# A change to a kernel

A Trainium2 kernel in raw Bass. Each change is traced through the code before it is run; then its result is given, and at the end why.

## The inputs

From the reference program:

~~~python
D_MODEL = 1024
BATCH = 1
SEQ = 256
DEPTH = 2
N_MIXERS = 2
N_ATTN_LAYERS = (DEPTH + 1) // 2
N_CONV_LAYERS = DEPTH // 2
N_HEADS = 8
QK_NOPE_DIM = 128
QK_ROPE_DIM = 64
QK_HEAD_DIM = QK_NOPE_DIM + QK_ROPE_DIM
V_HEAD_DIM = 128
Q_LORA_RANK = 768
KV_LORA_RANK = 256
ROPE_THETA = 10000.0
Q_BLOCK = 128
CONV_WIDTH = 31
CONV_DIM = D_MODEL
N_EXPERTS = 16
N_GROUPS = 4
EXPERTS_PER_GROUP = N_EXPERTS // N_GROUPS
TOP_K = 2
EXPERT_FF = 512
NORM_EPS = 1e-6
kernel_name = 'hybrid_mla_conformer_grouped_moe'
~~~

The reference program's inputs, by name, type and shape:

~~~text
x: float32 [1, 256, 1024]
c: float32 [1, 1024]
positions: int32 [1, 256]
ada_w: float32 [2, 1024, 6144]
ada_b: float32 [2, 6144]
norm1_g: float32 [2, 1024]
norm2_g: float32 [2, 1024]
mla_w_dqkv: float32 [1, 1024, 1088]
mla_q_norm_g: float32 [1, 768]
mla_w_uq: float32 [1, 768, 1536]
mla_kv_norm_g: float32 [1, 256]
mla_w_ukv: float32 [1, 256, 2048]
mla_qk_q_g: float32 [1, 192]
mla_qk_k_g: float32 [1, 192]
mla_w_o: float32 [1, 1024, 1024]
conv_pw1_w: float32 [1, 1024, 2048]
conv_pw1_b: float32 [1, 2048]
conv_dw_w: float32 [1, 31, 1024]
conv_dw_b: float32 [1, 1024]
conv_ln_g: float32 [1, 1024]
conv_ln_b: float32 [1, 1024]
conv_pw2_w: float32 [1, 1024, 1024]
conv_pw2_b: float32 [1, 1024]
router_w: float32 [1024, 16]
router_bias: float32 [16]
moe_w_gate: float32 [2, 16, 1024, 512]
moe_w_up: float32 [2, 16, 1024, 512]
moe_w_down: float32 [2, 16, 512, 1024]
~~~

## The kernel

This version passes the check below. Parts that the changes do not touch are left out, as marked.

~~~python
from contextlib import ExitStack
import concourse.bass as bass
from concourse import mybir
P = 128
D = 1024
T = 256
KD = D // P
NT = T // P
HEADS = 8
PAIRS = HEADS // 2
NOPE = 128
ROPE = 64
QK = NOPE + ROPE
VD = 128
QR = 768
# ... lines 16 to 29 left out
RING = 3
SLOT_F = KD * 576
PIECE = 2048
# ... lines 33 to 40 stand in the diff
                  ("gq_nope", 1), ("gk_nope", 1), ("gq_rope", 1), ("gk_rope", 1), ("inv_freq", 1),
                  ("pw1_b", 2 * KD), ("dw_b", KD), ("ln_g", KD), ("ln_b", KD), ("pw2_b", KD), ("c", KD),
                  ("dw_w", KD * TAPS), ("router_w", KD * E)):
# ... lines 44 to 48 left out
for _name, _n in (("ident", P), ("ones", P), ("before", P), ("causal", 3 * P), ("rot", P), ("iota", SLOTS),
                  ("hsel", HEADS * HEADS), ("kpesel", HEADS), ("psel", PAIRS * HEADS),
# ... lines 51 to 59 left out
F32R = mybir.dt.float32r
TWO_PI = 6.283185307179586
PI_A = 6.28125
# ... lines 63 to 80 stand in the diff
    with ctx:
        def sb(name, shape, dt=F32):
            return ctx.enter_context(nc.sbuf_tensor(name, shape, dt))
        def sem(name):
            return ctx.enter_context(nc.semaphore(name))
        PS = ctx.enter_context(nc.psum_tensor("ps", [P, 8, 512], F32))
        ring = [sb(f"ring{s}", [P, SLOT_F]) for s in range(RING)]
        piece_hi = [sb(f"piece_hi{s}", [P, PIECE], F32R) for s in range(PBUF)]
        piece_lo = [sb(f"piece_lo{s}", [P, PIECE], F32R) for s in range(PBUF)]
        RX = sb("acts_split", [P, 2 * KD * T], F32R)
        XT = sb("XT", [P, KD, T])
        hT = sb("hT", [P, KD, T])
        V = sb("vecs", [P, NVEC])
        C = sb("consts", [P, NCON])
        rb = sb("router_bias", [P, E])
        mods = sb("mods", [P, 2, 48])
        gsc = sb("norm_gain", [P, 4, KD])
        sc = sb("silu_c", [P, KD])
        rstd = sb("rstd", [P, 512])
# ... lines 100 to 105 stand in the diff
            for s in shape:
                n *= s
            v = (WORK if of is None else of)[:, at:at + n]
            if len(shape) == 2:
                v = v.rearrange("p (a b) -> p a b", b=shape[1])
            if len(shape) == 3:
                v = v.rearrange("p (a b c) -> p a b c", b=shape[1], c=shape[2])
            return v
        xh, xl = view(0, KD, T, of=RX), view(KD * T, KD, T, of=RX)
        sq = view(0, KD, T)
        sq_rope = view(2048, PAIRS, T)
# ... lines 117 to 131 stand in the diff
        attn_sm = view(2304, 2, 8)
        hgT = view(0, KD, SLOTS + P)
        yT = view(5120, KD, SLOTS + P)
        small = view(5120, 2048)
        wperm = view(7168, NT, SLOTS)
        ysl = view(0, SB, D)
        wpT = view(10240, SB, T)
        sg = view(11264, FF)
        act = view(11776, FF)
        yb = view(12288, D)
        perm = view(0, NT, SLOTS, of=piece_hi[PBUF - 1])
        hch, hcl = view(0, KD, P, of=RX), view(KD * P, KD, P, of=RX)
        aTh, aTl = view(2048, KF, P, of=RX), view(2560, KF, P, of=RX)
        htokh, htokl = view(0, NT, D, of=RX), view(2048, NT, D, of=RX)
        upad = view(2048, KD, PADL + T)
# ... lines 147 to 160 stand in the diff
            return C[0:rows, CC[name] + at:CC[name] + at + n]
        ident, ones = con_("ident"), con_("ones")
        LT = range(2)
# ... lines 164 to 167 left out
        landed = [[sem(f"landed{ph}_{s}") for s in range(RING)] for ph in range(4)]
        hi_ready, lo_ready, piece_used = sems("hi_ready lo_ready piece_used", 4)
        raw_used, pool_used = sems("raw_used pool_used", 2)
        ada_summed, ada_pooled = sems("ada_summed ada_pooled")
        silu_c, ada_done, ada_stored, mods_ready = sems("silu_c ada_done ada_stored mods_ready")
        dve_seq, pool_seq, eps_ready = sems("dve_seq pool_seq eps_ready")
        resid = sem("residual_updated")
        norm_sq, norm_sum, norm_root, norm_scaled, h_ready, xh_ready, xl_ready = sems(
            "norm_sq norm_sum norm_root norm_scaled h_ready xh_ready xl_ready")
        angles, tables = sems("rope_angles rope_tables")
# ... lines 178 to 188 left out
        ln_sum, ln_mean, ln_centred, ln_sq, ln_var, ln_root, ln_scaled, ln_silu = sems(
# ... lines 190 to 227 left out
        def mixer_piece(mx, n):
            (kind, i), j = pieces[mx][n]
            raw = piece_raw(kind, i, j)
            if raw.shape[2] == ROPE:
                raw = raw.unsqueeze(2).to_broadcast([P, KD, 2, ROPE])
                hi, lo = (x.rearrange("p k (a n) -> p k a n", n=ROPE) for x in piece_bufs(n, KD, P))
            else:
                hi, lo = piece_bufs(n, raw.shape[1], raw.shape[2])
            return raw, hi, lo, (kind, i), j
        def moe_piece(j, i, end=False):
# ... lines 238 to 245 left out
            hi, lo = (x[b // 2][:, at:at + PIECE // 2].rearrange("p (k n) -> p k n", n=512)
                      for x in (piece_hi, piece_lo))
            return raw, hi, lo
        def upto(j, i, less=0):
# ... lines 250 to 260 left out
        def after(j, n=1):
# ... lines 262 to 267 left out
        def _(sp):
            def wait_consumed(mx, n):
                ph = 2 * mx
                us = units[mx]
                if us[n][0] == "ada" and us[n][1] in POOL_ADA:
                    sp.wait_ge(pool_used[mx], sum(u[0] == "ada" and u[1] in POOL_ADA for u in us[:n + 1]))
                else:
                    sp.wait_ge(raw_used[mx], sum(not (u[0] == "ada" and u[1] in POOL_ADA) for u in us[:n + 1]))
            def mixer_units(mx):
# ... lines 277 to 279 left out
                for n, (kind, i) in enumerate(units[mx]):
# ... lines 281 to 283 left out
                    elif mx:
                        sp.wait_ge(lo_ready[1], upto((inner, 3), 4 * s + 3) if s < 2 else upto((inner, 4), 3))
                    if kind == "pw1":
                        src = pw1.rearrange("(k p) (h n) -> h p k n", p=P, h=2)[:, :, :, 256 * i:256 * i + 256]
                        for half in range(2):
                            sp.dma_start(unit_ap(kind, i)[:, :, 256 * half:256 * half + 256],
                                         src[half]).then_inc(landed[ph][s], 16)
                    else:
                        sp.dma_start(unit_ap(kind, i), unit_source(kind, i)).then_inc(landed[ph][s], 16)
            def expert_unit(l, e, i, half):
                src = expert_w[i][l].rearrange("e (k p) n -> e p k n", p=P)
                src = src[bass.ds(e, 1)].rearrange("e p k n -> (e p) k n") if not isinstance(e, int) else src[e]
# ... lines 296 to 299 left out
                sp.dma_start(dst[part], src[part]).then_inc(landed[2 * l + 1][i], 16)
            def moe_units(l):
# ... lines 302 to 308 left out
                def step(j, final=False):
# ... lines 310 to 314 left out
                    for i in range(3):
# ... lines 316 to 319 left out
                        for half in range(2):
                            sp.wait_ge(lo_ready[2 * l + 1], upto(j, 4 * i + 2 * half + 1))
# ... lines 322 to 335 left out
        def wait_unit(eng, mx, u):
            n = at_of[u]
            per = [2 if v[0] == "pw1" else 1 for v in units[mx]]
            count = sum(per[m] for m in range(n + 1) if m % RING == n % RING)
            eng.wait_ge(landed[2 * mx][n % RING], 16 * count)
        @block.tensor
        def _(pe):
            mm = nc.tensor.matmul
            tr = nc.tensor.transpose
            def mm3(dst, lhs, rhs, start, stop):
# ... lines 346 to 363 stand in the diff
                    for k in (2 * i, 2 * i + 1):
                        ins = mm(PS[:, 4, 0:T], ones, sq[:, k, :], start=(k == 0), stop=(k == KD - 1))
                ins.then_inc(norm_sum, 1)
# ... lines 367 to 375 left out
            def lat():
                for n in range(5):
                    hi, lo = piece_bufs(n, KD, 256 if n < 4 else P)
# ... lines 379 to 383 left out
                    for m in range(2 if n < 4 else 1):
                        for k in range(KD):
                            if n == 0 and m == 0:
                                pe.wait_ge(xl_ready, k // 2 + 1)
# ... lines 388 to 404 left out
                mm(PS[:, 6, 0:T], con_("rot"), ropetmp[:, 1, :], start=True, stop=True).then_inc(kpe_rot, 1)
            def kv_piece(half):
                n = 5 + half
                _, hi, lo, _, _ = mixer_piece(0, n)
# ... lines 409 to 429 left out
            def q_piece(i):
                n = 7 + i
                _, hi, lo, _, _ = mixer_piece(0, n)
# ... lines 433 to 443 left out
            def k_stats():
# ... lines 445 to 448 left out
                mm(PS[0:HEADS, 5, 0:T], con_("kpesel", HEADS), kpe_sq, start=False, stop=True).then_inc(k_sum, 1)
# ... lines 450 to 458 left out
            def q_stats():
                pe.wait_ge(item_stored, 19)
                pe.wait_ge(bc_used, PAIRS)
# ... lines 462 to 476 left out
            def attn_scores(h):
# ... lines 478 to 484 left out
                for qb, at, n in ((0, 0, P), (1, P, 2 * P)):
                    q = slice(qb * P, (qb + 1) * P)
                    mm(b[:, at:at + n], qn[:, h, q], kn[:, h, 0:n], start=True, stop=False)
                    ins = mm(b[:, at:at + n], qr[r, g, q], kr[r, g, 0:n], start=False, stop=True)
                ins.then_inc(s_done, 1)
            def attn_values(h):
# ... lines 491 to 502 left out
                b = PS[:, 5 + h % 2, :]
                mm(b[:, 0:T], vt[:, 0, h * VD:(h + 1) * VD], pt[:, 0:T], start=True, stop=False)
                mm(b[:, P:T], vt[:, 1, h * VD:(h + 1) * VD], pt[:, T:T + P], start=False,
# ... lines 506 to 511 stand in the diff
                        for k in range(KD):
                            if i == 0 and m == 0:
                                free(k)
                            ins = mm3(PS[:, i, m * T:(m + 1) * T],
                                      (hi[:, k, m * P:(m + 1) * P], lo[:, k, m * P:(m + 1) * P]),
                                      (xh[:, k, :], xl[:, k, :]), k == 0, k == KD - 1)
# ... lines 518 to 520 left out
            def mixer0():
                pe.wait_ge(con_in, 16)
                pe.wait_ge(vec_in, 16)
                norm_sums(0)
                for a in range(4):
# ... lines 526 to 545 stand in the diff
                pe.wait_ge(glu_ready, c + 1)
                if c >= 2:
                    pe.wait_ge(conv_ready, c // 2 * 2)
                for j in range(PE_TAPS):
                    ins = mm(PS[:, 5 + c % 2, 0:T], diag[:, c % 2, j, :], upad[:, c, j:j + T], start=(j == 0),
                             stop=(j == PE_TAPS - 1))
                ins.then_inc(conv_pe, 1)
            def mixer1():
                norm_sums(2)
                for n in range(8):
                    i, half = divmod(n, 2)
                    _, hi, lo, _, _ = mixer_piece(1, n)
# ... lines 558 to 561 left out
                    for m in range(2):
                        for k in range(KD):
                            if n == 0 and m == 0:
                                pe.wait_ge(xl_ready, 4 + k // 2 + 1)
                            ins = mm3(PS[:, b, m * T:(m + 1) * T],
                                      (hi[:, k, m * P:(m + 1) * P], lo[:, k, m * P:(m + 1) * P]),
                                      (xh[:, k, :], xl[:, k, :]), k == 0, k == KD - 1)
                    ins.then_inc(glu_done, 1)
                    pe.wait_ge(glu_done, n + 1)
                    pe.sem_inc(piece_used[2], 1)
# ... lines 572 to 581 stand in the diff
                ins.then_inc(ln_sum, 1)
                for k in range(KD):
                    pe.wait_ge(ln_sq, k // 2 + 1)
                    ins = mm(PS[:, 5, 0:T], ones, sq[:, k, :], start=(k == 0), stop=(k == KD - 1))
                ins.then_inc(ln_var, 1)
# ... lines 587 to 593 stand in the diff
                            pe.wait_ge(h_ready, 8 * n + k + 1)
                        ins = mm(PS[:, 0, t * E:(t + 1) * E], hT[:, k, t * P:(t + 1) * P],
                                 vcol("router_w", k * E, E), start=(k == 0), stop=(k == KD - 1))
                ins.then_inc(logits_done, 1)
                for i in range(4):
                    t, half = divmod(i, 2)
                    if i >= 2:
                        pe.wait_ge(htokl_ready, 4 * l + i - 1)
                    for j in range(4):
                        ins = tr(PS[:, 5 + i % 2, j * P:(j + 1) * P],
                                 hT[:, half * 4 + j, t * P:(t + 1) * P], ident)
                    ins.then_inc(htok_done, 1)
                pe.wait_ge(picks_ready, l + 1)
                picks = [small[:, 256 + t * E:256 + (t + 1) * E] for t in range(NT)]
                b = PS[:, 1, :]
                mm(b[:, 0:E], con_("before"), picks[0], start=True, stop=True)
                mm(b[:, E:2 * E], con_("before"), picks[1], start=True, stop=False)
                mm(b[:, E:2 * E], ones, picks[0], start=False, stop=True)
                for t in range(NT):
                    ins = mm(b[0:E, 64:64 + P], picks[t], ones, start=(t == 0), stop=(t == NT - 1))
# ... lines 614 to 619 left out
                mm(b[0:E, 65:66], con_("tri16", E, 0, E), n16, start=True, stop=True).then_inc(offs_done, 1)
# ... lines 621 to 625 left out
                for k in range(KD):
                    if k == 0:
                        pe.wait_ge(perm_ready, 2 * l + NT)
# ... lines 629 to 636 left out
                pe.wait_ge(wperm_ready, 2 * l + NT)
# ... lines 638 to 654 left out
                def gate_up(j, first, second=False):
# ... lines 656 to 658 left out
                    for i in range(8):
# ... lines 660 to 664 left out
                        _, hi, lo = moe_piece(j, i)
                        pe.wait_ge(lo_ready[ph], upto(j, i))
# ... lines 667 to 676 left out
                def down(j, of, end=False):
                    for i in range(4):
                        half, q = divmod(i, 2)
                        p = i if end else i + 8
                        _, hi, lo = moe_piece(j, p, end)
                        pe.wait_ge(lo_ready[ph], upto(j, p))
# ... lines 683 to 723 left out
        def _(act_e):
            A = nc.scalar.activation
# ... lines 726 to 732 left out
            A(sc[:], vcol("c", 0, KD), ACT.Silu).then_inc(silu_c, 1)
            def norm(n):
                for i in range(4):
# ... lines 736 to 741 left out
                    A(sq[:, 2 * i:2 * i + 2, :], XT[:, 2 * i:2 * i + 2, :], ACT.Square).then_inc(norm_sq, 1)
                act_e.wait_ge(norm_sum, n + 1)
                A(root[:, 0:T], PS[:, 4, 0:T], ACT.Sqrt, bias=eps[:, 0:1], scale=1.0 / D).then_inc(norm_root, 1)
# ... lines 745 to 757 stand in the diff
                if n >= PBUF:
                    act_e.wait_ge(piece_used[2 * mx], n - PBUF + 1)
                elif mx:
                    act_e.wait_ge(piece_used[1], upto((inner_blocks(act_e, 0), 4), 3))
                A(h, raw, ACT.Copy).then_inc(hi_ready[2 * mx], 1)
            def root_of(dst, src, n):
                return A(dst, src, ACT.Sqrt, bias=eps[0:dst.shape[0], 0:1], scale=1.0 / n)
            def two(b):
                return PS[:, b, :].rearrange("p (a t) -> p a t", t=T)
            def store_lat(n):
                act_e.wait_ge(item_done, n + 1)
                if n < 4:
                    A(latT[:, 2 * n:2 * n + 2, :], two(n), ACT.Copy)
                    A(sq[:, 2 * n:2 * n + 2, :], two(n), ACT.Square).then_inc(item_stored, 1)
                else:
                    A(latT[:, 8, :], PS[:, 4, 0:T], ACT.Copy)
                    A(kpe_sq, PS[:, 4, 0:T], ACT.Square).then_inc(item_stored, 1)
            def store_k(n, pair):
# ... lines 776 to 779 left out
                A(kn[:, ks, :], two(n % 4), ACT.Identity, scale=vcol("gk_nope"))
                A(sq[:, ks, :], two(n % 4), ACT.Square).then_inc(item_stored, 1)
            def store_v(n, t, half):
                act_e.wait_ge(item_done, n + 1)
                A(vt[:, t, half * 512:(half + 1) * 512], PS[:, n % 4, :], ACT.Copy).then_inc(item_stored, 1)
            def store_q(i):
# ... lines 786 to 790 left out
                dst, s, gain = ((qn[:, 2 * g:2 * g + 2, :], sq[:, 2 * g:2 * g + 2, :], "gq_nope") if i < 4 else
                                (qr[:, 2 * g:2 * g + 2, :], sq_rope[:, 2 * g:2 * g + 2, :], "gq_rope"))
                A(dst, two(n % 4), ACT.Identity, scale=vcol(gain))
# ... lines 794 to 800 stand in the diff
                    hi(0, n + 3)
                    store_lat(n)
                act_e.wait_ge(lat_sum, 1)
# ... lines 804 to 806 left out
                A(sin_t, sin_t, ACT.Sin).then_inc(tables, 1)
                A(cos_t, cos_t, ACT.Sin, bias=eps[:, 1:2], scale=-1.0).then_inc(tables, 1)
                for i in (3, 0, 1, 2):
                    act_e.wait_ge(lat_ready, {3: 1, 0: 2, 1: 3, 2: 4}[i])
                    A(xh[:, 2 * i:2 * i + 2, :], latT[:, 2 * i:2 * i + 2, :], ACT.Copy).then_inc(lath_ready, 1)
                n = 5
                for half in range(2):
# ... lines 814 to 816 left out
                    for t in range(NT):
# ... lines 818 to 821 left out
                root_of(root[0:HEADS, 0:T], PS[0:HEADS, 5, 0:T], QK).then_inc(k_root, 1)
# ... lines 823 to 828 left out
                root_of(root[0:HEADS, 0:T], PS[0:HEADS, 5, 0:T], QK).then_inc(q_root, 1)
                for h in range(HEADS):
# ... lines 831 to 834 left out
                    for i, (at, n) in enumerate(((0, P), (P, 2 * P))):
                        A(attn_p[:, h % 2, at:at + n], attn_s[:, h % 2, at:at + n], ACT.Exp,
# ... lines 837 to 840 left out
                    A(attn_pt[:, h % 2, :], PS[:, 2 + h % 2, 0:3 * P], ACT.Copy).then_inc(pt_stored, 1)
                    act_e.wait_ge(o_done, h + 1)
                    A(xh[:, h, :], PS[:, 5 + h % 2, 0:T], ACT.Copy).then_inc(oh_ready, 1)
                for n in range(13, 17):
# ... lines 845 to 851 stand in the diff
                    for n in (2 * i + 3, 2 * i + 4):
                        if n < 8:
                            hi(1, n)
                    act_e.wait_ge(glu_done, 2 * i + 2)
                    for a in range(2):
# ... lines 857 to 859 left out
                        A(sig[:, c % 4, :], PS[:, (2 * i + 1) % 4, a * T:(a + 1) * T], ACT.Sigmoid,
                          bias=vcol("pw1_b", KD + c)).then_inc(glu_sig, 1)
                act_e.wait_ge(ln_sum, 1)
                A(rstd[:, T:2 * T], PS[:, 4, 0:T], ACT.Copy, scale=1.0 / D).then_inc(ln_mean, 1)
                for i in range(4):
                    act_e.wait_ge(ln_centred, i + 1)
                    A(sq[:, 2 * i:2 * i + 2, :], cacc[:, 2 * i:2 * i + 2, :], ACT.Square).then_inc(ln_sq, 1)
                act_e.wait_ge(ln_var, 1)
                A(root[:, 0:T], PS[:, 5, 0:T], ACT.Sqrt, bias=eps[:, 0:1], scale=1.0 / D).then_inc(ln_root, 1)
                for k in range(KD):
# ... lines 870 to 876 stand in the diff
                ph = 2 * l + 1
                norm(ph)
                act_e.wait_ge(logits_done, l + 1)
                A(small[:, 0:2 * E], PS[:, 0, 0:2 * E], ACT.Sigmoid).then_inc(scores_ready, 1)
                for i in range(4):
                    t, half = divmod(i, 2)
                    act_e.wait_ge(htok_done, 4 * l + i + 1)
                    A(htokh[:, t, half * 512:(half + 1) * 512], PS[:, 5 + i % 2, :],
                      ACT.Copy).then_inc(htokh_ready, 1)
                def hi_m(j, i, end=False):
                    raw, h, _ = moe_piece(j, i, end)
# ... lines 888 to 893 left out
                    else:
                        act_e.wait_ge(piece_used[ph], upto(j, i, 2 * PBUF))
                    A(h, raw, ACT.Copy).then_inc(hi_ready[ph], 1)
                for i in range(4):
                    hi_m((None, 1), i)
                for k in range(KD):
                    act_e.wait_ge(gather_done, 8 * l + k + 1)
                    A(hgT[:, k, 0:SLOTS], PS[:, (5, 6, 4, 0)[k % 4], :], ACT.Copy).then_inc(gather_stored, 1)
                act_e.wait_ge(table_ready, l + 1)
                inner = inner_blocks(act_e, l)
                def slot_in(j):
                    s0 = block_slot(act_e, l, j)
                    A(hch, hgT[:, :, bass.ds(s0, P)], ACT.Copy).then_inc(hch_ready[l], 1)
                def y_out(j):
                    act_e.wait_ge(ytt_done[l], nth(j, 2, -1))
                    s0 = block_slot(act_e, l, j)
                    A(yT[:, 0:4, bass.ds(s0, P)], PS[:, 5, :].rearrange("p (m c) -> p m c", c=P),
                      ACT.Copy).then_inc(yta_stored[l], 1)
                def act_high(j):
                    act_e.wait_ge(att_done[l], nth(j))
                    for half in range(2):
                        A(aTh[:, 2 * half:2 * half + 2, :],
                          PS[:, 2, 256 * half:256 * half + 256].rearrange("p (m c) -> p m c", c=P),
                          ACT.Copy).then_inc(ath_ready[l], 1)
                def y_store(j, half, piece):
                    act_e.wait_ge(piece_used[ph], piece)
                    A(yb[:, 512 * half:512 * half + 512], PS[:, 3 + half, :], ACT.Copy).then_inc(y_stored[l], 1)
                def silu(j):
                    act_e.wait_ge(piece_used[ph], upto(j, 3))
                    A(sg, PS[:, 0, :], ACT.Silu).then_inc(silu_done[l], 1)
# ... lines 924 to 926 left out
                def step(j, second=False, last=False):
# ... lines 928 to 941 left out
                    if not last:
                        act_e.wait_ge(piece_used[ph], upto(j, 7))
# ... lines 944 to 955 left out
                act_e.wait_ge(piece_used[ph], upto(one, 7))
# ... lines 957 to 967 left out
                for half in range(2):
                    y_store(final, half, upto(after(final), 2 * half + 1))
                y_out(final)
                for i in range(8):
                    s, half = divmod(i, 2)
                    act_e.wait_ge(ysl_done, 8 * l + i + 1)
                    A(ysl[:, s, half * 512:(half + 1) * 512], PS[:, 5 + i % 2, :],
                      ACT.Copy).then_inc(ysl_stored, 1)
# ... lines 976 to 980 left out
        def _(pool):
# ... lines 982 to 987 left out
                pool.wait_ge(pool_seq, seq[0])
            def ada(mx, a):
# ... lines 990 to 1000 stand in the diff
                    if k < KD - 1:
                        step(nc.gpsimd.tensor_tensor(acc, acc, tmp, ALU.add))
                nc.gpsimd.tensor_tensor(acc, acc, tmp, ALU.add).then_inc(ada_pooled, 1)
                pool.wait_ge(ada_pooled, n + 1)
# ... lines 1005 to 1011 stand in the diff
            for c in range(KD):
                if c >= 2:
                    pool.wait_ge(conv_pe, c - 1)
                for j in range(PE_TAPS):
                    ins = nc.gpsimd.tensor_scalar(diag[:, c % 2, j, :], ident, vcol("dw_w", c * TAPS + j), 1.0,
# ... lines 1017 to 1023 stand in the diff
            v = nc.vector
            seq = [0]
            def tick(ins):
                seq[0] += 1
                ins.then_inc(dve_seq, 1)
            def step(ins):
                tick(ins)
# ... lines 1031 to 1047 stand in the diff
                    ins = v.scalar_tensor_tensor(out=acc, in0=w[:, k, :], scalar=sc[:, k:k + 1], in1=acc,
                                                 op0=ALU.mult, op1=ALU.add)
                    if k < KD - 1:
                        step(ins)
# ... lines 1052 to 1066 stand in the diff
            def norm(n):
                dve.wait_ge(norm_root, n + 1)
                step(v.reciprocal(rstd[:, 0:T], root[:, 0:T]))
                for i in range(4):
                    ks = slice(2 * i, 2 * i + 2)
                    v.tensor_tensor(hT[:, ks, :], XT[:, ks, :], bc(rstd[:, 0:T].unsqueeze(1), [P, 2, T]),
                                    ALU.mult).then_inc(norm_scaled, 1)
            def split_x(src, his, base, signal, order=(0, 1, 2, 3)):
                for n, i in enumerate(order):
                    dve.wait_ge(his, base + n + 1)
                    ks = slice(2 * i, 2 * i + 2)
                    v.tensor_tensor(xl[:, ks, :], src[:, ks, :], xh[:, ks, :].bitcast(F32),
                                    ALU.subtract).then_inc(signal, 1)
            def lo(mx, n):
                raw, h, l_, u, j = mixer_piece(mx, n)
                dve.wait_ge(hi_ready[2 * mx], n + 1)
                v.tensor_tensor(l_, raw, h.bitcast(F32), ALU.subtract).then_inc(lo_ready[2 * mx], 1)
                if j == pieces_of(u) - 1:
                    dve.wait_ge(lo_ready[2 * mx], n + 1)
                    dve.sem_inc(raw_used[mx], 1)
            def residual(bank, k, gate):
                at = (k % 2) * T
                return v.scalar_tensor_tensor(out=XT[:, k, :], in0=PS[:, bank, at:at + T], scalar=gate,
                                              in1=XT[:, k, :], op0=ALU.mult, op1=ALU.add)
            def rope_tables():
                dve.wait_ge(pos_in, 16)
                dve.wait_ge(vec_in, 16)
                ang, n = ropetmp[:, 0, :], ropetmp[:, 1, :]
                step(v.tensor_copy(sin_t, posi))
                step(v.tensor_scalar(ang, sin_t, vcol("inv_freq"), None, ALU.mult))
                step(v.tensor_scalar(n, ang, 1.0 / TWO_PI, MAGIC, ALU.mult, ALU.add))
                step(v.tensor_scalar(n, n, MAGIC, None, ALU.subtract))
                for part in (PI_A, PI_B, PI_C):
                    step(v.scalar_tensor_tensor(out=ang, in0=n, scalar=-part, in1=ang, op0=ALU.mult, op1=ALU.add))
                step(v.tensor_scalar(ang, ang, 3.1415925, -3.1415925, ALU.min, ALU.max))
                v.tensor_copy(sin_t, ang).then_inc(angles, 1)
                step(v.tensor_scalar(n, ang, -1.0, None, ALU.mult))
                v.tensor_tensor(cos_t, ang, n, ALU.max).then_inc(angles, 1)
            def latents():
# ... lines 1106 to 1123 left out
                v.tensor_tensor(krope, krope, ropetmp[:, 0, :], ALU.add).then_inc(krope_ready, 1)
            def scale_keys():
                dve.wait_ge(krope_ready, 1)
                for i in range(PAIRS):
                    dve.wait_ge(bc_done, i + 1)
                    b = PS[:, 5 + i % 2, :].rearrange("p (a t) -> p a t", t=T)
                    ks = kn[:, 2 * i:2 * i + 2, :]
                    v.tensor_tensor(ks, ks, b, ALU.mult)
                    for a in range(2):
                        r = slice(ROPE * a, ROPE * a + ROPE)
                        ins = v.tensor_tensor(kr[r, i, :], krope[r, :], b[r, a, :], ALU.mult)
                    ins.then_inc(bc_used, 1)
            def queries():
                dve.wait_ge(q_root, 1)
                v.reciprocal(rstd[0:HEADS, 0:T], root[0:HEADS, 0:T]).then_inc(q_recip, 1)
                for i in range(2):
# ... lines 1140 to 1144 left out
                    v.tensor_tensor(qs, qs, ropetmp, ALU.add).then_inc(q_ready, 1)
                    dve.wait_ge(q_ready, i + 1)
                dve.wait_ge(q_turned, 1)
                v.tensor_scalar(kq_rstd, PS[:, 6, 0:2 * HEADS], SCALE, None, ALU.mult).then_inc(rq_ready, 1)
                dve.wait_ge(rq_ready, 1)
            def softmax(h):
                s, sm = attn_s[:, h % 2, :], attn_sm[:, h % 2, :]
                dve.wait_ge(s_done, h + 1)
                for t, c in ((0, slice(0, P)), (1, slice(P, 3 * P))):
                    ins = v.scalar_tensor_tensor(out=s[:, c], in0=PS[:, h % 2, c],
                                                 scalar=kq_rstd[:, t * HEADS + h:t * HEADS + h + 1],
                                                 in1=con_("causal", 3 * P)[:, c], op0=ALU.mult, op1=ALU.add)
# ... lines 1157 to 1161 left out
            def normalise(h):
                sm = attn_sm[:, h % 2, :]
                dve.wait_ge(p_exp, 2 * h + 2)
                step(v.reciprocal(sm[:, 6:8], sm[:, 4:6]))
                p = attn_p[:, h % 2, :]
                v.tensor_scalar(p[:, 0:P], p[:, 0:P], sm[:, 6:7], None, ALU.mult)
                v.tensor_scalar(p[:, P:3 * P], p[:, P:3 * P], sm[:, 7:8], None, ALU.mult).then_inc(p_ready, 1)
            def o_low(h):
                dve.wait_ge(oh_ready, h + 1)
# ... lines 1171 to 1222 stand in the diff
            def conv_pair(i):
                cs = (2 * i, 2 * i + 1)
                for c in cs:
                    a = c % 2
                    dve.wait_ge(glu_sig, c + 1)
                    v.scalar_tensor_tensor(out=upad[:, c, PADL:], in0=PS[:, (2 * i) % 4, a * T:(a + 1) * T],
                                           scalar=vcol("pw1_b", c), in1=sig[:, c % 4, :], op0=ALU.add,
                                           op1=ALU.mult).then_inc(glu_ready, 1)
                dve.wait_ge(glu_ready, cs[1] + 1)
                for c in cs:
                    j = PE_TAPS
                    tick(v.tensor_scalar(cacc[:, c, :], upad[:, c, j:j + T], vcol("dw_w", c * TAPS + j),
                                         vcol("dw_b", c), ALU.mult, ALU.add))
                for j in range(PE_TAPS + 1, TAPS):
                    for c in cs:
                        dve.wait_ge(dve_seq, seq[0] - 1)
                        tick(v.scalar_tensor_tensor(out=cacc[:, c, :], in0=upad[:, c, j:j + T],
                                                    scalar=vcol("dw_w", c * TAPS + j), in1=cacc[:, c, :],
                                                    op0=ALU.mult, op1=ALU.add))
                dve.wait_ge(dve_seq, seq[0])
                for c in cs:
                    dve.wait_ge(conv_pe, c + 1)
                    v.tensor_tensor(cacc[:, c, :], cacc[:, c, :], PS[:, 5 + c % 2, 0:T],
# ... lines 1246 to 1267 stand in the diff
                    ks = slice(2 * i, 2 * i + 2)
                    v.tensor_tensor(cacc[:, ks, :], cacc[:, ks, :], bc(rstd[:, T:2 * T].unsqueeze(1), [P, 2, T]),
                                    ALU.subtract).then_inc(ln_centred, 1)
                for k in range(KD):
                    tick(v.tensor_scalar(XT[:, k, :], XT[:, k, :], gate_bias[:, k:k + 1], None, ALU.add))
                dve.wait_ge(ln_root, 1)
                step(v.reciprocal(rstd[:, 0:T], root[:, 0:T]))
                for i in range(4):
                    ks = slice(2 * i, 2 * i + 2)
                    v.tensor_tensor(cacc[:, ks, :], cacc[:, ks, :], bc(rstd[:, 0:T].unsqueeze(1), [P, 2, T]),
                                    ALU.mult).then_inc(ln_scaled, 1)
                split_x(cacc, xh_ready, 8, xl_ready)
                for n in range(8, 12):
                    lo(1, n)
                for k in range(KD):
                    dve.wait_ge(proj_done[1], k // 2 + 1)
                    residual(k // 2, k, mods[:, 1, 16 + k:17 + k]).then_inc(resid, 1)
            def route(l):
# ... lines 1286 to 1338 left out
                v.tensor_scalar(n16, c16[:, 0:1], P + 0.5, 1.0, ALU.is_gt, ALU.add).then_inc(count_rows, 1)
# ... lines 1340 to 1349 left out
                for t in range(NT):
                    step(v.tensor_scalar(perm[:, t, :], iota, sa[:, t:t + 1], None, ALU.is_equal))
                    v.scalar_tensor_tensor(out=perm[:, t, :], in0=iota, scalar=sb_[:, t:t + 1], in1=pf[:, t, :],
                                           op0=ALU.is_equal, op1=ALU.add).then_inc(perm_ready, 1)
# ... lines 1354 to 1377 left out
                for t in range(NT):
                    wp = wperm[:, t, :]
                    step(v.tensor_scalar(wp, iota, sa[:, t:t + 1], wa[:, t:t + 1], ALU.is_equal, ALU.mult))
                    tmp = rstd if t == 0 else root
                    step(v.tensor_scalar(tmp[:], iota, sb_[:, t:t + 1], wb[:, t:t + 1], ALU.is_equal, ALU.mult))
                    v.tensor_tensor(wp, wp, tmp[:], ALU.add).then_inc(wperm_ready, 1)
            def moe(l):
# ... lines 1385 to 1401 left out
                def lo_m(j, i, end=False):
                    raw, h, l_ = moe_piece(j, i, end)
                    dve.wait_ge(hi_ready[ph], upto(j, i))
# ... lines 1405 to 1422 left out
                def multiply(j):
                    dve.wait_ge(silu_done[l], nth(j))
                    dve.wait_ge(piece_used[ph], upto(j, 7))
# ... lines 1426 to 1460 left out
                for k in range(KD):
                    dve.wait_ge(moe_done, 4 * l + k // 2 + 1)
                    residual(k // 2, k, mods[:, l, 40 + k:41 + k]).then_inc(resid, 1)
# ... lines 1464 to 1467 left out
def kernel(**inputs):
# ... lines 1469 to 1511 left out
    uq = f["mla_w_uq"][0].reshape(QR, HEADS, QK)
# ... lines 1513 to 1540 left out
~~~

## The check

Each version is built for the chip and then run in the instruction-level simulator with its race detector on. The run must end, and the outputs must be finite and agree with the reference within bounds. A version can fail by a data race, a semaphore race, a deadlock, NaN or inf, wrong values, a read of memory that it has not written, or a refusal by the build. The simulator fills memory that was never written with NaN and refuses most reads of bytes that still belong to an earlier tile. The race detector takes semaphore waits and drains, with what follows from them, as order. Queue order serves between TensorE's matmuls and transposes, except in the row-tile case below; on another engine it does not order a compute instruction's write after an earlier compute instruction's read, whatever the distance. It also counts as data races, when nothing orders them, two engines on one PSUM bank and 32-partition quadrant, reads included; two matmuls from different row tiles of one tiling mode into one bank and quadrant; and two Pool instructions in which different Q7 cores both read or both write the same 16 partitions, the cores being counted from each operand's start partition. A wait on an engine's compute instruction covers its earlier compute instructions. Most reads of SBUF or PSUM bytes last written under another tensor's name are refused, padding included.

## Change 1, to the kernel above

~~~diff
--- before.py
+++ after.py
@@ -33,8 +33,8 @@
 PBUF = 3
 MAXB = E + 3
 NTAB = 2 * MAXB + 2
-NWORK = 14864
-PE_TAPS = 10
+NWORK = 13840
+PE_TAPS = 14
 VC = {}
 _at = 0
 for _name, _n in (("norm1", 2 * KD), ("norm2", 2 * KD), ("ada_b", 2 * 48), ("q_norm", KQ), ("kv_norm", KKV),
@@ -63,18 +63,20 @@
 PI_B = 0.0019350051879882812
 PI_C = TWO_PI - PI_A - PI_B
 MAGIC = 12582912.0
-NA_PRE = 18
-POOL_ADA = [5, 8, 11, 14, 17, 19, 22]
-ADA_ORDER = ([4, 6, 7, 5, 9, 10, 8, 12, 13, 11, 15, 16, 14, 17], [18, 20, 21, 19, 23, 22])
-ADA_ALL = [0, 1, 2, 3] + ADA_ORDER[0] + ADA_ORDER[1]
-def ada_acc_id(a):
-    return (a < 4, a % 2)
+POOL_ADA = [4, 6, 8, 10, 12, 14, 16, 18, 21, 23]
+DVE_ADA = [a for a in range(24) if a not in POOL_ADA]
+ADA_GROUPS = ((0, 4), (4, 12), (12, 19), (19, 24))
+ADA_MIXER1 = 19
 def pieces_of(u):
     return 3 if u == ("dqkv", 1) else 2
 def unit_plan():
-    first = [("ada", j) for j in range(4)] + [("dqkv", 0), ("dqkv", 1), ("ukv", 0)]
-    first += [("uq", i) for i in range(3)] + [("ada", j) for j in range(4, NA_PRE)] + [("wo", 0), ("wo", 1)]
-    second = [("pw1", i) for i in range(4)] + [("ada", j) for j in range(NA_PRE, 24)] + [("pw2", 0), ("pw2", 1)]
+    def ada(*a):
+        return [("ada", i) for i in a]
+    first = ada(0, 1, 2, 3) + [("dqkv", 0)] + ada(4, 5) + [("dqkv", 1), ("ukv", 0)] + ada(6, 7) + [("uq", 0)]
+    first += ada(8) + [("uq", 1)] + ada(9) + [("uq", 2)] + ada(10, 11, 12, 13) + [("wo", 0)] + ada(14, 15)
+    first += [("wo", 1)] + ada(16, 17, 18)
+    second = [("pw1", 0)] + ada(19) + [("pw1", 1)] + ada(20) + [("pw1", 2)] + ada(21) + [("pw1", 3)] + ada(22, 23)
+    second += [("pw2", 0), ("pw2", 1)]
     return first, second
 def build(nc, xT, vec, con, rbias, pos, ada_w, w_dqkv, w_uq, w_ukv, w_o, pw1, pw2, w_gate, w_up, w_down, out):
     ctx = ExitStack()
@@ -100,6 +102,7 @@
         root = sb("root", [P, 512])
         eps = sb("eps", [P, 2])
         tab = sb("block_table", [1, 2, NTAB], I32)
+        pool_acc = sb("pool_acc", [P, 2, 512])
         WORK = sb("work", [P, NWORK])
         def view(at, *shape, of=None):
             n = 1
@@ -117,15 +120,15 @@
         kpe_sq = view(2048, T)
         latT = view(3072, 9, T)
         kn = view(5376, HEADS, T)
-        kr = view(7424, PAIRS, T)
-        vt = view(8448, NT, HEADS * VD)
-        qn = view(10496, HEADS, T)
-        qr = view(12544, PAIRS, T)
-        sin_t, cos_t = view(13568, T), view(13824, T)
-        ropetmp = view(14080, 2, T)
-        krope = view(14592, T)
+        kr = view(3072, PAIRS, T)
+        vt = view(7424, NT, HEADS * VD)
+        qn = view(9472, HEADS, T)
+        qr = view(11520, PAIRS, T)
+        sin_t, cos_t = view(12544, T), view(12800, T)
+        ropetmp = view(13056, 2, T)
+        krope = view(13568, T)
         posi = krope.bitcast(I32)
-        kq_rstd = view(14848, 16)
+        kq_rstd = view(13824, 16)
         attn_s = view(0, 2, 3 * P)
         attn_p = view(768, 2, 3 * P)
         attn_pt = view(1536, 2, 3 * P)
@@ -147,14 +150,13 @@
         cacc = view(4352, KD, T)
         sig = view(6400, 4, T)
         diag = view(7424, 2, PE_TAPS, P)
-        gate_bias = view(9984, KD)
+        gate_bias = view(7424 + 2 * PE_TAPS * P, KD)
         hflat = hT[:].rearrange("p k t -> p (k t)")
         def ada_acc(a):
-            if a < 4:
-                return WORK[:, 10496 + 512 * (a % 2):10496 + 512 * (a % 2) + 512]
             if a in POOL_ADA:
-                return hflat[:, 1024:1536]
-            return hflat[:, 512 * (a % 2):512 * (a % 2) + 512]
+                return pool_acc[:, 0, :]
+            b = DVE_ADA.index(a) % 2
+            return WORK[:, 9472 + 512 * b:9472 + 512 * b + 512] if a < 4 else hflat[:, 512 * b:512 * b + 512]
         def vcol(name, i=0, n=1):
             return V[:, VC[name] + i:VC[name] + i + n]
         def con_(name, n=P, at=0, rows=P):
@@ -346,18 +348,18 @@
                 mm(dst, lhs[0], rhs[0], start=start, stop=False)
                 mm(dst, lhs[1], rhs[0], start=False, stop=False)
                 return mm(dst, lhs[0], rhs[1], start=False, stop=stop)
-            ada_n = [0]
             def ada(a):
                 if a in POOL_ADA:
                     pe.wait_ge(ada_pooled, POOL_ADA.index(a) + 1)
                 else:
-                    pe.wait_ge(ada_summed, sum(b not in POOL_ADA for b in range(a + 1)))
-                if ada_n[0]:
-                    pe.wait_ge(ada_stored, ada_n[0])
+                    pe.wait_ge(ada_summed, DVE_ADA.index(a) + 1)
+                group = [g for g, (first, _) in enumerate(ADA_GROUPS) if first == a]
+                if group and group[0]:
+                    pe.wait_ge(ada_stored, group[0])
                 for m in range(4):
-                    ins = mm(PS[:, 7, m:m + 1], ada_acc(a)[:, m * P:(m + 1) * P], ones[:, 0:1], start=True, stop=True)
+                    ins = mm(PS[:, 7, 4 * a + m:4 * a + m + 1], ada_acc(a)[:, m * P:(m + 1) * P], ones[:, 0:1],
+                             start=True, stop=True)
                 ins.then_inc(ada_done, 1)
-                ada_n[0] += 1
             def norm_sums(n):
                 for i in range(4):
                     pe.wait_ge(norm_sq, 4 * n + i + 1)
@@ -506,6 +508,8 @@
                    stop=True).then_inc(o_done, 1)
             def project(mx, first, free):
                 for i in range(4):
+                    if mx == 0 and i:
+                        ada(13 + i)
                     _, hi, lo, _, _ = mixer_piece(mx, first + i)
                     piece_in(2 * mx, first + i)
                     for m in range(2):
@@ -526,20 +530,25 @@
                     ada(a)
                 lat()
                 kv_piece(0)
+                ada(4)
                 kv_piece(1)
+                ada(5)
                 k_stats()
                 for i in range(6):
                     q_piece(i)
                     if i == 1:
                         k_broadcast()
+                    if i:
+                        ada(5 + i)
                 q_stats()
                 for h in range(HEADS):
                     attn_scores(h)
                     if h:
                         attn_values(h - 1)
-                    for a in ADA_ORDER[0][2 * h:2 * h + 2]:
-                        ada(a)
+                    if h in (2, 5):
+                        ada(11 + h // 3)
                 attn_values(HEADS - 1)
+                ada(13)
                 project(0, 13, lambda k: pe.wait_ge(ol_ready, k + 1))
             def conv(c):
                 pe.wait_ge(diag_ready, c + 1)
@@ -572,10 +581,13 @@
                     if half and i:
                         conv(2 * i - 2)
                         conv(2 * i - 1)
+                        if i < 3:
+                            ada(18 + i)
+                ada(21)
                 conv(6)
                 conv(7)
-                for a in ADA_ORDER[1]:
-                    ada(a)
+                ada(22)
+                ada(23)
                 for k in range(KD):
                     pe.wait_ge(conv_ready, k + 1)
                     ins = mm(PS[:, 4, 0:T], ones, cacc[:, k, :], start=(k == 0), stop=(k == KD - 1))
@@ -587,7 +599,11 @@
                 project(1, 8, lambda k: pe.wait_ge(xl_ready, 8 + k // 2 + 1))
             def moe(l):
                 ph, n = 2 * l + 1, 2 * l + 1
+                if l == 0:
+                    ada(17)
                 norm_sums(n)
+                if l == 0:
+                    ada(18)
                 for t in range(NT):
                     for k in range(KD):
                         if t == 0:
@@ -745,13 +761,16 @@
                 l, w = divmod(n, 2)
                 act_e.wait_ge(mods_ready, n + 1)
                 for k in range(KD):
+                    if k % 2 == 0 and n % 2 == 0 and k:
+                        split_pair(hT, h_ready, KD * n, k // 2 - 1)
                     act_e.wait_ge(norm_scaled, 4 * n + k // 2 + 1)
                     A(hT[:, k, :], hT[:, k, :], ACT.Identity, bias=mods[:, l, 24 * w + k:24 * w + k + 1],
                       scale=gsc[:, n, k:k + 1]).then_inc(h_ready, 1)
-            def split_x(src, done, base):
-                for i in range(4):
-                    act_e.wait_ge(done, base + 2 * i + 2)
-                    A(xh[:, 2 * i:2 * i + 2, :], src[:, 2 * i:2 * i + 2, :], ACT.Copy).then_inc(xh_ready, 1)
+                if n % 2 == 0:
+                    split_pair(hT, h_ready, KD * n, 3)
+            def split_pair(src, done, base, i):
+                act_e.wait_ge(done, base + 2 * i + 2)
+                A(xh[:, 2 * i:2 * i + 2, :], src[:, 2 * i:2 * i + 2, :], ACT.Copy).then_inc(xh_ready, 1)
             def hi(mx, n):
                 raw, h, _, u, _ = mixer_piece(mx, n)
                 wait_unit(act_e, mx, u)
@@ -794,7 +813,6 @@
                 A(s, two(n % 4), ACT.Square).then_inc(item_stored, 1)
             def mixer0():
                 norm(0)
-                split_x(hT, h_ready, 0)
                 for n in range(3):
                     hi(0, n)
                 for n in range(5):
@@ -845,7 +863,6 @@
                     hi(0, n)
             def mixer1():
                 norm(2)
-                split_x(hT, h_ready, 2 * KD)
                 for n in range(3):
                     hi(1, n)
                 for i in range(4):
@@ -870,7 +887,8 @@
                     act_e.wait_ge(ln_scaled, k // 2 + 1)
                     A(cacc[:, k, :], cacc[:, k, :], ACT.Silu, bias=vcol("ln_b", k),
                       scale=vcol("ln_g", k)).then_inc(ln_silu, 1)
-                split_x(cacc, ln_silu, 0)
+                    if k % 2:
+                        split_pair(cacc, ln_silu, 0, k // 2)
                 for n in range(8, 12):
                     hi(1, n)
             def moe(l):
@@ -990,11 +1008,9 @@
                 wait_unit(pool, mx, ("ada", a))
                 n = POOL_ADA.index(a)
                 if n:
-                    pool.wait_ge(ada_done, max(ADA_ALL.index(POOL_ADA[n - 1]) + 1, 1))
-                if a == min(x for x in ADA_ORDER[mx] if x in POOL_ADA):
-                    pool.wait_ge(xl_ready, 4 * mx + 4)
+                    pool.wait_ge(ada_done, POOL_ADA[n - 1] + 1)
                 w = unit_ap("ada", a)
-                acc, tmp = ada_acc(a), hflat[:, 1536:2048]
+                acc, tmp = pool_acc[:, 0, :], pool_acc[:, 1, :]
                 step(nc.gpsimd.tensor_scalar(acc, w[:, 0, :], sc[:, 0:1], 1.0, ALU.mult, ALU.mult))
                 for k in range(1, KD):
                     step(nc.gpsimd.tensor_scalar(tmp, w[:, k, :], sc[:, k:k + 1], 1.0, ALU.mult, ALU.mult))
@@ -1005,7 +1021,7 @@
                 pool.sem_inc(pool_used[mx], 1)
             pool.wait_ge(silu_c, 1)
             for a in POOL_ADA:
-                if a < NA_PRE:
+                if a < ADA_MIXER1:
                     ada(0, a)
             pool.wait_ge(con_in, 16)
             pool.wait_ge(resid, 2 * KD)
@@ -1017,7 +1033,7 @@
                                                   ALU.mult, ALU.mult)
                 ins.then_inc(diag_ready, 1)
             for a in POOL_ADA:
-                if a >= NA_PRE:
+                if a >= ADA_MIXER1:
                     ada(1, a)
         @block.vector
         def _(dve):
@@ -1031,17 +1047,13 @@
                 dve.wait_ge(dve_seq, seq[0])
             def bc(ap, shape):
                 return ap.to_broadcast(shape)
-            ada_sums, ada_stores = [0], [0]
             def ada_sum(mx, a):
                 wait_unit(dve, mx, ("ada", a))
                 if a == 0:
                     dve.wait_ge(silu_c, 1)
-                mine = [b for b in range(24) if b not in POOL_ADA]
-                n = mine.index(a)
-                if n >= 2:
-                    before = [b for b in mine[:n] if ada_acc_id(b) == ada_acc_id(a)]
-                    if before:
-                        dve.wait_ge(ada_done, ADA_ALL.index(before[-1]) + 1)
+                n = DVE_ADA.index(a)
+                if n >= 2 and a != 5:
+                    dve.wait_ge(ada_done, DVE_ADA[n - 2] + 1)
                 w, acc = unit_ap("ada", a), ada_acc(a)
                 step(v.tensor_scalar(acc, w[:, 0, :], sc[:, 0:1], None, ALU.mult))
                 for k in range(1, KD):
@@ -1052,15 +1064,14 @@
                 ins.then_inc(ada_summed, 1)
                 dve.wait_ge(ada_summed, n + 1)
                 dve.sem_inc(raw_used[mx], 1)
-            def ada_store(a):
-                l, j = divmod(a, 12)
-                ada_stores[0] += 1
-                dve.wait_ge(ada_done, ada_stores[0])
-                v.tensor_tensor(mods[:, l, 4 * j:4 * j + 4], PS[:, 7, 0:4],
-                                vcol("ada_b", 48 * l + 4 * j, 4), ALU.add).then_inc(ada_stored, 1)
-            def mods_for(n, upto):
+            def ada_store(g):
+                a, b = ADA_GROUPS[g]
+                dve.wait_ge(ada_done, b)
+                v.tensor_tensor(mods[:].rearrange("p l c -> p (l c)")[:, 4 * a:4 * b], PS[:, 7, 4 * a:4 * b],
+                                vcol("ada_b", 4 * a, 4 * (b - a)), ALU.add).then_inc(ada_stored, 1)
+                dve.wait_ge(ada_stored, g + 1)
+            def mods_for(n):
                 l, w = divmod(n, 2)
-                dve.wait_ge(ada_stored, upto)
                 v.scalar_tensor_tensor(out=gsc[:, n, :], in0=mods[:, l, 24 * w + 8:24 * w + 16], scalar=1.0,
                                        in1=vcol(("norm1", "norm2")[w], KD * l, KD), op0=ALU.add,
                                        op1=ALU.mult).then_inc(mods_ready, 1)
@@ -1171,52 +1182,54 @@
                 v.tensor_tensor(xl[:, h, :], PS[:, 5 + h % 2, 0:T], xh[:, h, :].bitcast(F32),
                                 ALU.subtract).then_inc(ol_ready, 1)
             def mixer0():
-                rope_tables()
+                ada_sum(0, 0)
+                ada_sum(0, 1)
                 norm(0)
-                ada_sum(0, 0)
-                for a in range(4):
-                    if a < 3:
-                        ada_sum(0, a + 1)
-                    ada_store(a)
-                mods_for(0, 4)
+                ada_sum(0, 2)
+                ada_sum(0, 3)
+                ada_store(0)
+                mods_for(0)
                 split_x(hT, xh_ready, 0, xl_ready)
                 dve.wait_ge(con_in, 16)
                 dve.wait_ge(rb_in, 16)
-                for n in range(5):
+                for n in range(2):
                     lo(0, n)
-                for n in range(5, 8):
+                rope_tables()
+                ada_sum(0, 5)
+                for n in range(2, 7):
                     lo(0, n)
                 latents()
-                for n in range(8, 10):
+                ada_sum(0, 7)
+                for n in range(7, 9):
                     lo(0, n)
                 dve.wait_ge(k_root, 1)
                 dve.wait_ge(lat_ready, 4)
                 v.reciprocal(rstd[0:HEADS, 0:T], root[0:HEADS, 0:T]).then_inc(k_recip, 1)
-                for n in range(10, 11):
+                scale_keys()
+                for n in range(9, 11):
                     lo(0, n)
-                scale_keys()
+                ada_sum(0, 9)
                 for n in range(11, 13):
                     lo(0, n)
+                ada_sum(0, 11)
                 dve.wait_ge(bc_used, PAIRS)
                 queries()
                 for h in range(HEADS):
                     softmax(h)
-                    for a in ADA_ORDER[0][2 * h:2 * h + 2][:1]:
-                        if a not in POOL_ADA:
-                            ada_sum(0, a)
-                    normalise(h)
                     if h:
                         o_low(h - 1)
-                    for a in ADA_ORDER[0][2 * h:2 * h + 2][1:]:
-                        if a not in POOL_ADA:
-                            ada_sum(0, a)
-                    for a in ADA_ORDER[0][2 * h:2 * h + 2]:
-                        ada_store(a)
+                    normalise(h)
+                    if h == 3:
+                        ada_sum(0, 13)
                 o_low(HEADS - 1)
-                mods_for(1, NA_PRE)
-                mods_for(2, NA_PRE)
-                for n in range(13, 17):
+                for n in range(13, 15):
                     lo(0, n)
+                ada_sum(0, 15)
+                for n in range(15, 17):
+                    lo(0, n)
+                ada_sum(0, 17)
+                ada_store(1)
+                mods_for(1)
                 for k in range(KD):
                     dve.wait_ge(proj_done[0], k // 2 + 1)
                     residual(k // 2, k, mods[:, 0, 16 + k:17 + k]).then_inc(resid, 1)
@@ -1246,22 +1259,24 @@
                                     ALU.add).then_inc(conv_ready, 1)
             def mixer1():
                 step(v.memset(upad[:, :, 0:PADL], 0.0))
+                ada_store(2)
+                mods_for(2)
                 norm(2)
                 split_x(hT, xh_ready, 4, xl_ready)
-                for n in range(5):
+                for n in range(3):
                     lo(1, n)
+                ada_sum(1, 19)
+                for n in range(3, 5):
+                    lo(1, n)
+                ada_sum(1, 20)
                 for i in range(4):
                     for n in (2 * i + 5, 2 * i + 6):
                         if n < 8:
                             lo(1, n)
                     conv_pair(i)
-                for n, a in enumerate(ADA_ORDER[1]):
-                    if a not in POOL_ADA:
-                        ada_sum(1, a)
-                    if n:
-                        ada_store(ADA_ORDER[1][n - 1])
-                ada_store(ADA_ORDER[1][-1])
-                mods_for(3, 24)
+                ada_sum(1, 22)
+                ada_store(3)
+                mods_for(3)
                 step(v.tensor_tensor(gate_bias, mods[:, 1, 16:24], vcol("pw2_b", 0, KD), ALU.mult))
                 dve.wait_ge(ln_mean, 1)
                 for i in range(4):
~~~

### Trace

1. The hunks in order.
   - Constants: NWORK 14864→13840, PE_TAPS 10→14.
   - Plan: new POOL_ADA, DVE_ADA, ADA_GROUPS, and a new unit order in the ring.
   - Buffers: new `pool_acc` [P,2,512]. `kr` moves to 3072, over latT. vt, qn, qr, tables, ropetmp, krope and kq_rstd move down. `gate_bias` follows diag, and ada accumulators go to WORK 9472, hflat or pool_acc.
   - PE `ada(a)`: bank 7 columns 4a..4a+3, with a wait on `ada_stored` only at the first ada of a group.
   - PE call sites: ada calls are spread through project, mixer0, mixer1 and moe(0).
   - ACT: `split_x` becomes `split_pair`, interleaved in norm and the SiLU loop.
   - Pool: waits on `ada_done`, and the accumulator is in pool_acc.
   - DVE: `ada_sum` waits, `ada_store(g)` per group, `mods_for(n)` without a wait, new order in mixer0 and mixer1.

2. Space. WORK shrinks by 1024 fp32 and pool_acc adds 2·512 = 1024 fp32, so the net is zero. The last view is `kq_rstd = view(13824, 16)`, ending at 13840 = NWORK. `yb` ends at 13312. diag is 2·14·128 = 3584 and ends at 11008, with gate_bias at 11008..11016. All fit.

3. Does PE issue ada in index order, as `ada_done >= a+1` assumes? mixer0 gives 0..3, 4 after kv_piece(0), 5 after kv_piece(1), and `ada(5 + i)` for i=1..5, giving 6..10. Heads h=2 and h=5 give `ada(11 + h // 3)` = 11 and 12. Then come `ada(13)` and `ada(13 + i)` for i=1..3, giving 14, 15, 16. moe(0) gives 17 and 18. mixer1 gives `ada(18 + i)` for i=1,2 (19, 20), then 21, 22, 23. The order is exact and the counts match.

4. Accumulator reuse. DVE_ADA = 0,1,2,3,5,7,9,11,13,15,17,19,20,22. ada_sum(2) waits ada_done 1 and ada_sum(3) waits 2. ada_sum(5) is exempt and writes hflat[0:512]. Could that overwrite hT before the xh and xl splits have read it? `split_x` waits on xh_ready up to 4, which covers the ACT reads. DVE's own reads precede `rope_tables()`, whose `step` waits on dve_seq cover the earlier DVE instructions. ada_sum(7) waits `ada_done >= 4`. Its accumulator is hflat[512:1024], not used by any earlier ada, so it closes. ada_sum(9) waits 6, ada_sum(11) waits 8, ada_sum(13) waits 10. All are produced by PE before those points.

5. Pool. ada(4) has n=0 and no reuse wait. ada(6) waits ada_done 5, ada(8) waits 7, ada(10) waits 9, ada(12) waits 11. pool_acc[:,0] is written by the first tensor_scalar and tmp before the add reads it, so nothing unwritten is read. The removed xl_ready wait guarded hflat[1024:2048], which Pool no longer touches.

6. `kr` over latT: kr is 3072..4096, which is latT rows 0..3. scale_keys writes it after `bc_done`. PE's k_broadcast stands after q_piece(1), and ACT's latT→xh copies stand before its key stores in program order. The lines that make k_broadcast wait are partly left out. `dve.wait_ge(k_root, 1)` before it is a wait on an ACT instruction after those copies, which covers them. DVE's own latT users in `latents()` are covered by `krope_ready`, so this closes.

7. The ring. Units are ada0-3, dqkv0, ada4, ada5, dqkv1, ukv0, ada6, ada7, uq0, ada8, uq1, ada9, uq2, ada10-13, wo0 and so on. DVE consumes lo 0-1 (dqkv0), ada5, lo 2-6 (dqkv1 and the first two that follow), ada7, lo 7-8, lo 9-10, ada9, lo 11-12, ada11, which is the same order. Pool frees its own units separately. No stall appears up to attention.

8. Softmax reordering. DVE runs softmax(h), o_low(h-1), normalise(h). o_low(h-1) needs oh_ready h, from ACT after o_done h, from attn_values(h-1), issued after attn_scores(h). It does not need normalise(h). It closes.

9. Group waits. The PE code is `group = [g for g, (first, _) in enumerate(ADA_GROUPS) if first == a]` and `if group and group[0]: pe.wait_ge(ada_stored, group[0])`. The firsts are 0, 4, 12, 19.
   - a=4: waits ada_stored 1. `ada_store(0)` runs after ada_sum(0,3), needing only ada_done 4. Met.
   - a=12: group[0] is 2, so PE waits ada_stored 2. The second increment comes from `ada_store(1)`. Where does DVE run it?

10. In DVE mixer0, `ada_store(1)` stands after the whole `for h in range(HEADS)` loop, after `o_low(HEADS - 1)`, lo(0,13..16), ada_sum(0,15) and ada_sum(0,17). PE meets ada(12) at h=5, inside its head loop. By hand:
    - PE h=5: attn_scores(5) takes s_done to 6. attn_values(4) takes o_done to 5. ada(12) waits ada_pooled 5 (index 4 plus 1, which Pool supplies) and then ada_stored >= 2, value 1.
    - DVE h=5: softmax(5) passes with s_done 6, o_low(4) passes with oh_ready 5, normalise(5) passes.
    - DVE h=6: softmax(6) has `dve.wait_ge(s_done, h + 1)`, which is 7. attn_scores(6) is behind ada(12) on the PE queue, so s_done stays 6.
    - ada_store(1) is behind softmax(6) on the DVE queue, so ada_stored stays 1.

11. Could another increment reach ada_stored 2 earlier? The only increment is in `ada_store(g)`. Its calls are ada_store(0) and (1) in mixer0, (2) and (3) in mixer1. The whole body of DVE mixer0 up to the residual loop is printed, and softmax, o_low and normalise do not call it in their printed lines. The lines left out of softmax are unchanged, and the old function took an ada index with a bookkeeping counter, so a call hidden there is not supported by anything printed. Could TensorE move scores(6) past the wait? The Trainium skill, on TensorE, allows only LDWEIGHTS to be pulled ahead while matmuls stay in program order. The cycle stands.

12. Remaining places, briefly. ada(19) would wait ada_stored 3, and ada_store(2) stands at the head of mixer1 before norm(2), which is fine. mods_for(3) follows ada_store(3), which waits ada_done 24. Bank 7 accesses by PE and DVE are separated by those group waits. `split_pair` in norm waits h_ready KD·n+2i+2, issued just before it. None of these fails earlier than step 10.

13. Weighing. One fault is found and it holds on every schedule: PE at ada(12) waits for ada_stored 2, while DVE at softmax(6) waits for s_done 7, which PE issues only after ada(12). Steps 2 to 8 show no race or bad read met before it. The forecast is that the run stalls in the attention loop of mixer0 at head 5/6.

Verdict before the run: it deadlocks (chance of passing: 3 in 100).

### Result

The version deadlocked.

~~~text
DeadlockException: Deadlock detected!
simulate(): machine quiescent with 61 timeline(s) still parked — deadlock:
  core 0 I-1344: parked on SemWait { wait: SyncWait { sync_type: semaphore, id: 137, ant_name: Some("ada_stored"), wait_mode: sem_ge_imm, wait_value: Some(2), wait_reg: None }, receive_overhead_ns: 29 }
  core 0 I-3812: parked on SemWait { wait: SyncWait { sync_type: semaphore, id: 179, ant_name: Some("pt_done"), wait_mode: sem_ge_imm, wait_value: Some(6), wait_reg: None }, receive_overhead_ns: 4 }
  core 0 I-5138: parked on SemWait { wait: SyncWait { sync_type: semaphore, id: 136, ant_name: Some("ada_done"), wait_mode: sem_ge_imm, wait_value: Some(13), wait_reg: None }, receive_overhead_ns: 35 }
[cut]
~~~

## Trying a fix

Step 10 found this fault. I-1344 is its `ada(12)` wait for `ada_stored` 2; `pt_done` 6 and `ada_done` 13 are followers. `ada_store(1)` needs only `ada_done` 12, supplied by `ada(11)` at head 2, so it belongs at head 3, before `softmax(6)`.

~~~diff
--- before.py
+++ after.py
@@ -1222,4 +1222,5 @@
                     if h == 3:
                         ada_sum(0, 13)
+                        ada_store(1)
                 o_low(HEADS - 1)
                 for n in range(13, 15):
@@ -1229,5 +1230,4 @@
                     lo(0, n)
                 ada_sum(0, 17)
-                ada_store(1)
                 mods_for(1)
                 for k in range(KD):
~~~

At DVE head 3, TensorE has already issued `ada(11)`, so `ada_done` reaches 12 without later DVE work. The store then precedes `ada(12)` in bank 7, and `mods_for(1)` still follows it. Groups 2 and 3 recount without a cycle. The main risk is hidden until now: group 2 stays in bank 7 across the first expert phase, whose left-out lines may use that bank, and later races have not been run. Chance of passing: 77 in 100.

The patched version passed the check.

The pass confirms that `ada_store(1)` at head 3 cures the deadlock; the patched version was not run on a chip. Nothing of the change is given up: `s_done` 4 already implies `ada_done` 12 there, so the store's wait for `ada_done` asks nothing of TensorE that `softmax(3)` had not already waited for. Heads 4 and 5 would also do. Calling `pt_done` a follower rests on left-out lines. The feared overwrite of bank 7 did not show, and the printed lines call for no other repair.

## Why change 1 failed

A TensorE wait at the first member of a group needs the previous group's store to be reachable without any work queued behind that wait. This follows from the code's waits, with each queue running in order.

In the attention loop before the change, `ada_store(a)` ran for each item inside the same head, ahead of the next softmax, so TensorE's wait for `ada_stored` never depended on a later head.

A chip would hang too: the Trainium skill's page on debugging hangs names unsatisfiable semaphore waits as a cause, and its TensorE page keeps matmuls in program order. Not run on a chip.

The trace in hindsight. The forecast was right. Steps 10 and 11 decided it and hold: the wait and its missing increment form a cycle, and no other printed line increments that semaphore. Step 6 rests partly on left-out lines of `latents()` and k_broadcast, and step 11 on those of softmax. The result settles step 11's doubt about a hidden store, since `ada_stored` never reached 2. The patched version's pass, with kr and the accumulators unchanged, supports the closings of steps 4 to 8 in the simulator only. No second fault showed.

To carry over. When a per-item wait becomes a per-group wait, find the first item of each group on the waiting engine and check that the storing engine reaches its matching increment without needing anything queued behind that item.
